# A change to a kernel

A Trainium2 kernel in Tile. Each change is traced through the code before it is run; then its result is given, and at the end why.

## The inputs

From the reference program:

~~~python
D_MODEL = 1024
BATCH = 1
SEQ = 256
DEPTH = 2
MLA_HEADS = 8
MLA_NOPE_DIM = 64
MLA_ROPE_DIM = 32
MLA_V_DIM = 64
MLA_Q_LORA = 256
MLA_KV_LORA = 128
ROPE_THETA = 10000.0
FOX_HEADS = 8
FOX_HEAD_DIM = 64
Q_BLOCK = 128
D_FF = 3584
N_EXPERTS = 8
TOP_K = 2
RMS_EPS = 1e-6
MLA_WIDTH = MLA_HEADS * MLA_V_DIM
FOX_WIDTH = FOX_HEADS * FOX_HEAD_DIM
MLA_QK_DIM = MLA_NOPE_DIM + MLA_ROPE_DIM
IN_WIDTHS = (MLA_Q_LORA, MLA_KV_LORA, MLA_ROPE_DIM, FOX_WIDTH, FOX_WIDTH, FOX_WIDTH, FOX_HEADS, D_MODEL, D_MODEL)
IN_COLS = sum(IN_WIDTHS)
N_DENSE = (DEPTH + 1) // 2
N_MOE = DEPTH // 2
kernel_name = "hybrid_mla_fox_gated_moe_adaln"
_drawn_inputs = setup_inputs
def setup_inputs(seed: int = 0) -> dict:
    key = jax.random.key(seed)
    ks = iter(jax.random.split(key, 40))
    def nrm(shape, scale):
        return jax.random.normal(next(ks), shape, jnp.float32) * scale
    def gain(shape):
        return 1.0 + nrm(shape, 0.02)
    x = nrm((BATCH, SEQ, D_MODEL), 1.0)
    c = nrm((BATCH, D_MODEL), 1.0)
    offsets = jax.random.randint(next(ks), (BATCH, 1), 0, 2048, dtype=jnp.int32)
    positions = offsets + jnp.arange(SEQ, dtype=jnp.int32)[None, :]
    return {
        "x": x,
        "c": c,
        "positions": positions,
        "ada_w": nrm((DEPTH, 2, D_MODEL, 3 * D_MODEL), 0.5 * D_MODEL ** -0.5),
        "ada_b": nrm((DEPTH, 2, 3 * D_MODEL), 0.02),
        "norm_mix_g": gain((DEPTH, D_MODEL)),
        "norm_ffn_g": gain((DEPTH, D_MODEL)),
        "w_in": nrm((DEPTH, D_MODEL, IN_COLS), D_MODEL ** -0.5),
        "b_forget": jax.random.uniform(next(ks), (DEPTH, FOX_HEADS), jnp.float32, 1.0, 4.0),
        "q_norm_g": gain((DEPTH, MLA_Q_LORA)),
        "w_uq": nrm((DEPTH, MLA_Q_LORA, MLA_HEADS * MLA_QK_DIM), MLA_Q_LORA ** -0.5),
        "kv_norm_g": gain((DEPTH, MLA_KV_LORA)),
        "w_ukv": nrm((DEPTH, MLA_KV_LORA, MLA_HEADS * (MLA_NOPE_DIM + MLA_V_DIM)), MLA_KV_LORA ** -0.5),
        "w_branch_mla": nrm((DEPTH, MLA_WIDTH, D_MODEL), MLA_WIDTH ** -0.5),
        "w_branch_fox": nrm((DEPTH, FOX_WIDTH, D_MODEL), FOX_WIDTH ** -0.5),
        "w_out": nrm((DEPTH, D_MODEL, D_MODEL), D_MODEL ** -0.5),
        "dense_w_gate": nrm((N_DENSE, D_MODEL, D_FF), D_MODEL ** -0.5),
        "dense_w_up": nrm((N_DENSE, D_MODEL, D_FF), D_MODEL ** -0.5),
        "dense_w_down": nrm((N_DENSE, D_FF, D_MODEL), D_FF ** -0.5),
        "moe_w_router": nrm((N_MOE, D_MODEL, N_EXPERTS), D_MODEL ** -0.5),
        "moe_w_gate": nrm((N_MOE, N_EXPERTS, D_MODEL, D_FF), D_MODEL ** -0.5),
        "moe_w_up": nrm((N_MOE, N_EXPERTS, D_MODEL, D_FF), D_MODEL ** -0.5),
        "moe_w_down": nrm((N_MOE, N_EXPERTS, D_FF, D_MODEL), D_FF ** -0.5),
        "final_norm_g": gain((D_MODEL,)),
    }
def setup_inputs(seed=0):
    import zlib
    import numpy as np
    out = dict(_drawn_inputs(seed))
    spreads = {}
    factors = {'norm_mix_g': 8.0,
     'norm_ffn_g': 3.563,
     'q_norm_g': 8.0,
     'kv_norm_g': 8.0,
     'final_norm_g': 2.908}
    for name, (base, spread) in spreads.items():
        noise = np.random.default_rng([zlib.crc32(name.encode()), seed]).standard_normal(out[name].shape)
        drawn = base * np.exp(spread * noise) if base else spread * noise
        out[name] = __import__('jax').numpy.asarray(drawn.astype(out[name].dtype))
    for name, factor in factors.items():
        out[name] = (out[name] * factor).astype(out[name].dtype)
    return out
~~~

## The kernel

This version passes the check below. Parts that the changes do not touch are left out, as marked.

~~~python
# ... lines 1 to 4 stand in the diff
from concourse._compat import with_exitstack
F32 = mybir.dt.float32
F32R = mybir.dt.float32r
BF16 = mybir.dt.bfloat16
I32 = mybir.dt.int32
AF = mybir.ActivationFunctionType
OP = mybir.AluOpType
AX = mybir.AxisListType
P = 128
D = 1024
KT = D // P
S = 256
NT = S // P
DEPTH = 2
# ... lines 19 to 21 left out
NE = 8
EPS = 1e-6
# ... lines 24 to 27 left out
            0.009999999776482582, 0.005623413249850273, 0.003162277629598975, 0.0017782794311642647,
            0.0010000000474974513, 0.000562341301701963, 0.0003162277571391314, 0.00017782794020604342]
C1 = 6.28125
C2 = 0.0019340515136718750
C3 = TWO_PI - C1 - C2
MAGIC = 12582912.0
# ... lines 34 to 39 stand in the diff
    if DBG is not None:
        DBG(name, ap)
class Unit:
    def __init__(self, parts, zero=None):
        self.parts = parts
        self.zero = zero
# ... lines 46 to 49 left out
def trunk(
    ctx: ExitStack,
# ... lines 52 to 57 left out
):
    nc = tc.nc
    PSUM = bass.MemoryType.PSUM
    cst = ctx.enter_context(tc.tile_pool(name="cst", bufs=1))
    wp = ctx.enter_context(tc.tile_pool(name="wp", bufs=1))
    sm = ctx.enter_context(tc.tile_pool(name="sm", bufs=2))
    ps = ctx.enter_context(tc.tile_pool(name="ps", bufs=1, space=PSUM))
    dr = ctx.enter_context(tc.tile_pool(name="dr", bufs=1, space=bass.MemoryType.DRAM))
    def pA():
        return ps.tile([P, 512], F32, tag="A", name="pA", bufs=4)
    def pB():
        return ps.tile([P, 512], F32, tag="B", name="pB", bufs=4)
    mm = nc.tensor.matmul
    act = nc.scalar.activation
# ... lines 72 to 77 stand in the diff
        def __init__(self):
            self.chunks = []
            self.items = []
            self.nd = 0
            self.ni = 0
            self.out = []
# ... lines 84 to 88 left out
            self.gates = []
        def chunk(self, loads, items):
            ch = {"loads": loads, "tile": None}
            self.chunks.append(ch)
            for k, it in enumerate(items):
                self.items.append((ch, it, k == len(items) - 1))
        def dma(self):
# ... lines 96 to 103 left out
            t = pool.tile([P, 2048], F32, tag=tag, name="raw", bufs=bufs)
            ch["tile"] = t
            for dst, src in ch["loads"]:
                nc.sync.dma_start(dst(t), src)
        def prime(self):
            for _ in range(RAW_BUFS):
                self.dma()
        def widen(self, pool, n):
# ... lines 112 to 114 left out
            for _ in range(n):
                self.dma()
        def step(self):
            with ExitStack() as order:
                for ins in self.gates:
                    order.enter_context(tc.issue_after(ins))
                self.step_()
        def step_(self):
            ch, it, last = self.items[self.ni]
# ... lines 124 to 127 left out
            else:
# ... lines 129 to 133 left out
                for dst, src in it.parts:
                    act(dst(hi), src(raw), AF.Copy)
                for dst, src in it.parts:
                    tt(dst(lo), src(raw), dst(hi), op=OP.subtract)
                self.out.append((hi, lo))
            if last:
                self.dma()
        def run_deferred(self, force=False):
            rest = []
            for n, fn in self.deferred:
                if force or n <= 0:
                    fn()
                else:
                    rest.append((n - 1, fn))
            self.deferred = rest
        def defer(self, n, fn):
# ... lines 150 to 158 stand in the diff
                take(p)
            self.held = []
        def pop(self):
            self.run_deferred()
            self.popped += 1
# ... lines 164 to 166 left out
    W = Stream()
    full = lambda n=2048: (lambda t: t[:, :n])
    grid = lambda n, k=KT, a=0, b=None: (
        lambda t: t[:, :k * n].rearrange("p (k f) -> p k f", f=n)[:, :, a:n if b is None else b])
    rows = lambda w: w.rearrange("(k p) f -> p k f", p=P)
    def chunk_ws(w, a, n=256):
        W.chunk([(grid(n, w.shape[0] // P), rows(w[:, a:a + n]))], [Unit([(full(w.shape[0] // P * n),) * 2])])
    def chunk_wm(w, a):
        for h in range(2):
            W.chunk([(grid(512, 4), rows(w[512 * h:512 * h + 512, a:a + 512]))], [Unit([(full(),) * 2])])
    def chunk_rows(w, r):
        for h in range(2):
            W.chunk([(grid(D, 2), rows(w[r + 256 * h:r + 256 * h + 256, :]))], [Unit([(full(),) * 2])])
    def chunk_in_a(l):
        chunk_ws(w_in[l], 0)
        raw_a = lambda a, b: grid(160, KT, a, b)
        raw_f = lambda t: t[:, KT * 160:KT * 168].rearrange("p (k f) -> p k f", f=8)
        dst = lambda a, b: grid(256, KT, a, b)
# ... lines 185 to 187 left out
        W.chunk([(raw_a(0, 160), rows(w_in[l][:, 256:416])), (raw_f, rows(w_in[l][:, 1952:1960]))],
                [Unit(parts, zero=dst(136, 160))])
    def chunk_lora(l):
        raw_q = lambda a, b: (lambda t: t[:, :1536].rearrange("p (k h f) -> p k h f", k=2, h=H)[:, :, :, a:b])
        dst = lambda a, b: (lambda t: t[:].rearrange("p (k h f) -> p k h f", k=2, h=H)[:, :, :, a:b])
        W.chunk([(grid(768, 2), rows(w_uq[l]))],
                [Unit([(dst(0, 96), raw_q(0, 96)), (dst(96, 112), raw_q(80, 96)), (dst(112, 128), raw_q(64, 80))])])
        W.chunk([(full(1024), w_ukv[l])],
                [Unit([(lambda t, b=b: t[:, b * 512:b * 512 + 512].rearrange("p (h f) -> p h f", f=HD),
                        grid(P, H, b * HD, b * HD + HD)) for b in range(2)])])
    def chunk_ada(l, i, j, fn):
        for h in range(2):
            W.chunk([(grid(512, 4), rows(ada_w[l, i][512 * h:512 * h + 512, j * 512:j * 512 + 512]))],
                    [Work(lambda raw, h=h: fn(raw, h))])
    xp = ctx.enter_context(tc.tile_pool(name="xp", bufs=1))
# ... lines 203 to 218 left out
    nc.gpsimd.iota(jp, pattern=[[1, P]], base=0, channel_multiplier=-1)
    ident = cst.tile([P, P], F32, name="ident")
    ts(ident, jp, 0.0, None, op0=OP.is_equal)
    ones = cst.tile([P, P], F32, name="ones")
# ... lines 223 to 236 left out
    pt = pA()
    nc.tensor.transpose(pt[:, 128:142], prm2, ident[:14, :14])
    nc.tensor.transpose(pt[:, 0:128], prm, ident)
    nc.scalar.copy(prmc2, pt[:, 128:142])
    sc = cst.tile([P, KT], F32, name="sc")
    act(sc, prmc2[:, 0:8], AF.Silu)
    nc.scalar.copy(prmc, pt[:, 0:128])
    mod = [[cst.tile([P, 24], F32, name=f"mod{l}{i}") for i in range(2)] for l in range(DEPTH)]
    gsc = [[cst.tile([P, KT], F32, name=f"gsc{l}{i}") for i in range(2)] for l in range(DEPTH)]
    gate_b = {}
    accs = {}
    def ada_acc(raw, h):
        w3 = grid(512, 4)(raw)
        if h == 0:
            accs[0] = sm.tile([P, 512], F32, tag="acc", name="acc")
        a = accs[0]
        for k in range(4):
            s_ = sc[:, 4 * h + k:4 * h + k + 1]
            if h == 0 and k == 0:
                ts(a, w3[:, k, :], s_, None, op0=OP.mult)
            else:
                stt(a, w3[:, k, :], s_, a, op0=OP.mult, op1=OP.add)
        return a
    def ada_sum(p, a, start=True):
        for b in range(4):
            mm(p[:, b:b + 1], a[:, b * P:b * P + P], ones[:, 0:1], start=start and b == 0, stop=b == 3,
               skip_group_check=True)
    def ada_cols(l, i, j, a):
        p = pA()
        ada_sum(p, a)
        ada_take(l, i, j, p)
    def ada_take(l, i, j, p):
        s = slice(4 * j, 4 * j + 4)
        pb = 24 * (2 * l + i)
        tt(mod[l][i][:, s], p[:, 0:4], prmc[:, pb + 4 * j:pb + 4 * j + 4], op=OP.add)
        if j in (2, 3):
            g0 = (96 if i == 0 else 112) + 8 * l + 4 * (j - 2)
            stt(gsc[l][i][:, 4 * (j - 2):4 * (j - 2) + 4], mod[l][i][:, s], 1.0, prmc[:, g0:g0 + 4],
                op0=OP.add, op1=OP.mult)
    def ada_first(l, i, j):
        def fn(raw, h):
            if h == 0:
                ada_acc(raw, h)
                return
# ... lines 281 to 291 stand in the diff
            a = ada_acc(raw, h)
            if h == 1 and n is None:
                W.hold(a, lambda p: ada_take(l, i, j, p), ada_sum)
            elif h == 1:
                W.defer(n, lambda: ada_cols(l, i, j, a))
        return fn
    def ada_bcast_fn(l, i, j):
        def fn(raw, h):
            a = ada_acc(raw, h)
            def take(p):
                o = (j - 4) * 512
                tt(gate_b["g"][:, o:o + 512], p, gate_b["b"][:, o:o + 512], op=OP.add)
            if h == 1:
                W.hold(a, take, lambda p, a_: mm(p, ones, a_, start=True, stop=True))
# ... lines 306 to 349 left out
    last = None
    for e in range(NE):
        for j in range(7):
# ... lines 353 to 356 left out
            last = (e, j)
# ... lines 358 to 364 left out
    pt = pB()
# ... lines 366 to 368 left out
    def rope_tables(pool):
# ... lines 370 to 372 left out
        ts(ang, kk, invc, None, op0=OP.mult)
        ts(kk, ang, 1.0 / TWO_PI, None, op0=OP.mult)
        ts(kk, kk, MAGIC, None, op0=OP.add)
        ts(kk, kk, -MAGIC, None, op0=OP.add)
        for cc in (C1, C2, C3):
            stt(ang, kk, -cc, ang, op0=OP.mult, op1=OP.add)
        ts(ang, ang, 3.1415925, -3.1415925, op0=OP.min, op1=OP.max)
        act(kk, ang, AF.Sin, scale=0.5)
        act(trig[:, 2, :], ang, AF.Sin)
        tt(kk, kk, kk, op=OP.mult)
        ts(trig[:, 0, :], kk, -2.0, 1.0, op0=OP.mult, op1=OP.add)
        ts(trig[:, 1, :], trig[:, 2, :], sgn, None, op0=OP.mult)
        nc.vector.tensor_copy(trig[64:96, 2, :], trig[64:96, 0, :])
        nc.vector.tensor_copy(trig[96:128, 2, :], trig[96:128, 1, :])
    xT = xp.tile([P, KT, S], F32, tag="xT", name="xT")
    for g in range(4):
        p = pA()
        for kk_ in range(2):
            for t in range(NT):
                k = 2 * g + kk_
                nc.tensor.transpose(p[:, kk_ * S + t * P:kk_ * S + t * P + P], xs[:, t, k * P:k * P + P], ident)
        nc.scalar.copy(xT[:, 2 * g:2 * g + 2, :], p)
# ... lines 395 to 397 left out
    class Sums:
# ... lines 399 to 402 left out
        def add(self, k):
            sq = sm.tile([P, S], F32, tag="sq", name="sq", bufs=3)
            act(sq, xT[:, k, :], AF.Square)
# ... lines 406 to 409 left out
            else:
                n = sm.tile([P, S], F32, tag="ssum", name="ssum", bufs=2)
                nc.gpsimd.tensor_tensor(n, self.t, sq, op=OP.add)
                self.t = n
        def part(self, sq, first, last):
            if first:
                self.p = pB()
# ... lines 417 to 444 stand in the diff
        v = pool.tile([P, 512], F32, tag="t1", name="rmv", bufs=1)
        r = pool.tile([P, 512], F32, tag="t0", name="rms", bufs=1)
        y = sm.tile([P, 512], F32, tag="acc", name="rmy")
        for a, b, n in spans:
            act(v[:, a:b], pss[:, a:b], AF.Identity, bias=epsc, scale=1.0 / n)
        act(r[:, :w], v[:, :w], AF.Ln)
        act(r[:, :w], r[:, :w], AF.Exp, scale=-0.5)
        tt(y[:, :w], r[:, :w], r[:, :w], op=OP.mult)
        stt(y[:, :w], y[:, :w], -0.5, v[:, :w], op0=OP.mult, op1=OP.mult)
        stt(r[:, :w], y[:, :w], 1.5, r[:, :w], op0=OP.add, op1=OP.mult)
        return r
    def modulate(l, i, pss):
        _, r = norm_of(pss, W.late_pe) if isinstance(pss, Sums) else pss
        hh = hl.tile([P, KT, S], F32R, tag="hh", name="hh")
        hL = hl.tile([P, KT, S], F32R, tag="hl", name="hL")
        for k in range(KT):
            u = sm.tile([P, S], F32, tag="u", name="u", bufs=2)
            stt(u, xT[:, k, :], gsc[l][i][:, k:k + 1], r, op0=OP.mult, op1=OP.mult)
            a = act(hh[:, k, :], u, AF.Identity, bias=mod[l][i][:, k:k + 1])
            v = stt(hL[:, k, :], u, mod[l][i][:, k:k + 1], hh[:, k, :], op0=OP.add, op1=OP.subtract)
            if k == GK:
                W.gates = [a.ins, v.ins]
        W.late_dve()
        return hh, hL
    def ws3(o, wh, wl, xh, xl, start, stop, **kw):
        mm(o, wh, xh, start=start, stop=False, **kw)
        mm(o, wh, xl, start=False, stop=False, **kw)
        mm(o, wl, xh, start=False, stop=stop, **kw)
    def wm3(o, wh, wl, xh, xl, start, stop):
        mm(o, xh, wh, start=start, stop=False)
        mm(o, xh, wl, start=False, stop=False)
        mm(o, xl, wh, start=False, stop=stop)
    def unit_ws(o, u, xh, xl, kts=KT, n=256, m0=0):
        h3 = u[0][:, :kts * n].rearrange("p (k f) -> p k f", f=n)
        l3 = u[1][:, :kts * n].rearrange("p (k f) -> p k f", f=n)
        for m in range(2):
            f = slice((m0 + m) * P, (m0 + m) * P + P)
            for k in range(kts):
                ws3(o[:, m * S:m * S + S], h3[:, k, f], l3[:, k, f], xh[:, k, :], xl[:, k, :], k == 0, k == kts - 1)
    def mixer(l, pss, router=None):
        with tc.tile_pool(name=f"me{l}", bufs=1, reuse_waits="tile") as me, \
                tc.tile_pool(name=f"mx{l}", bufs=1, reuse_waits="tile") as mx, \
                tc.tile_pool(name=f"mw{l}", bufs=2, reuse_waits="tile") as mw:
# ... lines 488 to 595 left out
            def att_s(i):
# ... lines 597 to 613 left out
                for t, (a0, a1) in enumerate(((0, 1), (1, 3))):
                    act(pr_[:, a0 * P:a1 * P], pr_[:, a0 * P:a1 * P], AF.Exp, bias=mx_[:, 2 + t:3 + t],
                        accum_out=mx_[:, 4 + t:5 + t])
# ... lines 617 to 625 left out
                pt_ = mw.tile([P, 3 * P], F32, tag="pt", name="pt", bufs=2)
# ... lines 627 to 693 left out
            for half in range(2):
                pp = []
# ... lines 696 to 710 left out
            pss = Sums((6, 7))
# ... lines 712 to 722 left out
    def dense(pss):
        with tc.tile_pool(name="ff", bufs=2, reuse_waits="tile") as fp:
            hh, hL = modulate(0, 1, pss)
            yp = [pB() for _ in range(4)]
            def down(prev, u, first, last):
                ah, al = prev
                h3 = u[0][:].rearrange("p (a f) -> p a f", f=D)
                l3 = u[1][:].rearrange("p (a f) -> p a f", f=D)
                for a in range(2):
                    for m in range(KT):
                        o = yp[m // 2][:, (m % 2) * S:(m % 2) * S + S]
                        f = slice(m * P, m * P + P)
                        ws3(o, h3[:, a, f], l3[:, a, f], ah[:, a, :], al[:, a, :],
                            first and a == 0 and m % 2 == 0, last and a == 1 and m % 2 == 1, skip_group_check=True)
            q = []
            nd = 0
            for i in range(14):
                pg, pu = pA(), pA()
                unit_ws(pg, W.pop(), hh, hL)
                sl = fp.tile([P, 512], F32, tag="sl", name="sl")
                act(sl, pg, AF.Silu)
                unit_ws(pu, W.pop(), hh, hL)
                tt(sl, sl, pu, op=OP.mult)
# ... lines 746 to 748 left out
                act(ah, sl3, AF.Copy)
                tt(al, sl3, ah, op=OP.subtract)
                q.append((ah, al))
                if (i >= 2 and i % 2 == 0) or i == 13:
                    for _ in range(2):
                        down(q.pop(0), W.pop(), nd == 0, nd == 13)
                        nd += 1
            pss2 = Sums((1, 3, 5, 7))
            for m in range(KT):
                stt(xT[:, m, :], yp[m // 2][:, (m % 2) * S:(m % 2) * S + S], mod[0][1][:, 16 + m:17 + m], xT[:, m, :],
                    op0=OP.mult, op1=OP.add)
                pss2.add(m)
            return pss2
    def moe(l, pss):
        with tc.tile_pool(name="ma", bufs=1, reuse_waits="tile") as ma, \
                tc.tile_pool(name="rx", bufs=1, reuse_waits="tile") as rx, \
# ... lines 765 to 811 stand in the diff
                oh = mv.tile([P, NT, 2 * P], F32R, tag="oh", name="oh")
                for t in range(NT):
# ... lines 814 to 837 stand in the diff
                a = e % 2
                p = pB()
                for t in range(NT):
                    mm(p[:, 0:S], oh[:, t, a * P:a * P + P], idr[:, P - t * P:P - t * P + S],
                       start=(t == 0), stop=(t == NT - 1))
                o = mv.tile([P, S], F32R, tag="oht", name="oht")
                act(o, p[:, 0:S], AF.Copy)
                OHT[e] = o
            def scatter(e, yh, yl):
                o = OHT.pop(e)
                for t in range(NT):
                    for g in range(2):
                        f = slice(g * 512, g * 512 + 512)
                        p = pB()
                        mm(p, o[:, t * P:t * P + P], yh[:, f], start=True, stop=False)
                        mm(p, o[:, t * P:t * P + P], yl[:, f], start=False, stop=True)
                        if e == 0:
                            ts(acc[:, t, f], p, comb[:, t, e:e + 1], None, op0=OP.mult)
                        else:
                            stt(acc[:, t, f], p, comb[:, t, e:e + 1], acc[:, t, f], op0=OP.mult, op1=OP.add)
            tasks = []
            Y = {}
            def proj(p, e):
                xh, xl = XG[e - e % 2]
                o = (e % 2) * P
                for half in range(2):
                    u = W.pop()
                    for k in range(4):
                        kk2 = 4 * half + k
                        wm3(p, u[0][:, k * 512:k * 512 + 512], u[1][:, k * 512:k * 512 + 512],
                            xh[:, kk2, o:o + P], xl[:, kk2, o:o + P], kk2 == 0, kk2 == KT - 1)
            def trans(a):
                p = pB()
                for k in range(4):
                    nc.tensor.transpose(p[:, k * P:k * P + P], a[:, k * P:k * P + P], ident)
                ah = mv.tile([P, 4, P], F32R, tag="ath", name="ath")
                al = mv.tile([P, 4, P], F32R, tag="atl", name="atl")
                act(ah, p, AF.Copy)
                tt(al, p[:].rearrange("p (a s) -> p a s", a=4), ah, op=OP.subtract)
                return ah, al
            def down(e, j, at):
                ah, al = at
                if j == 0:
                    Y[e] = [pB() for _ in range(2)]
                for half in range(2):
                    u = W.pop()
                    for k in range(2):
                        f = 2 * half + k
                        for g in range(2):
                            w0 = k * D + g * 512
                            wm3(Y[e][g], u[0][:, w0:w0 + 512], u[1][:, w0:w0 + 512], ah[:, f, :], al[:, f, :],
                                j == 0 and f == 0, j == 6 and f == 3)
                if j == 6:
                    yh = ma.tile([P, D], F32R, tag="yh", name="yh")
                    yl = ma.tile([P, D], F32R, tag="yl", name="yl")
                    for g in range(2):
                        f = slice(g * 512, g * 512 + 512)
                        act(yh[:, f], Y[e][g], AF.Copy)
                        tt(yl[:, f], Y[e][g], yh[:, f], op=OP.subtract)
                    Y[e] = (yh, yl)
# ... lines 898 to 906 stand in the diff
            prev = None
            for e in range(NE):
                for j in range(7):
                    pg = pA()
                    proj(pg, e)
                    at = None
# ... lines 913 to 918 stand in the diff
                    tt(sl, sl, pu, op=OP.mult)
                    if j == 6 and e % 2 == 1 and e + 1 < NE:
                        onehot(e + 1)
                        gather(e + 1)
                    if prev is not None:
                        down(prev[0], prev[1], at)
                    prev = (e, j, sl)
                    if j == 0 and e > 0:
                        onehot_t(e - 1)
                    if j == 1 and e > 0:
                        scatter(e - 1, *Y.pop(e - 1))
            at = trans(prev[2])
# ... lines 931 to 937 stand in the diff
            dbg("x2", x2)
            dbg("gb", gate_b["g"])
            fs = mo.tile([P, 4], F32, tag="fs", name="fs")
            for t in range(NT):
                tt(acc[:, t, :], acc[:, t, :], gate_b["g"], op=OP.mult)
                tt(acc[:, t, :], acc[:, t, :], x2[:, t, :], op=OP.add)
                act(x2[:, t, :], acc[:, t, :], AF.Square, accum_out=fs[:, t:t + 1])
            act(fs[:, 2:4], fs[:, 0:2], AF.Sqrt, bias=epsc, scale=1.0 / D)
            nc.vector.reciprocal(fs[:, 2:4], fs[:, 2:4])
            for t in range(NT):
                stt(acc[:, t, :], acc[:, t, :], fs[:, 2 + t:3 + t], gfin, op0=OP.mult, op1=OP.mult)
                nc.sync.dma_start(out[0, t * P:t * P + P, :], acc[:, t, :])
    rank = cst.tile([P, NT, NE], F32, name="rank")
    comb = cst.tile([P, NT, NE], F32, name="comb")
# ... lines 952 to 960 stand in the diff
    tri = cst.tile([P, P], BF16, name="tri")
    ts(tri, jp, 0.0, None, op0=OP.is_gt)
# ... lines 963 to 1013 stand in the diff
                wg = moe_w_gate[0][bass.ds(i, 1)].rearrange("o d f -> (o d) f")
                wu = moe_w_up[0][bass.ds(i, 1)].rearrange("o d f -> (o d) f")
                wd = moe_w_down[0][bass.ds(i, 1)].rearrange("o f d -> (o f) d")
                def weights(src, k):
                    t = wp.tile([P, 2048], F32, tag="raw", name="raw", bufs=RAW_BUFS)
                    nc.sync.dma_start(t[:].rearrange("p (k f) -> p k f", k=k), rows(src))
                    hi = wp.tile([P, 2048], F32R, tag="hi", name="hi", bufs=HL_BUFS)
                    lo = wp.tile([P, 2048], F32R, tag="lo", name="lo", bufs=HL_BUFS)
                    act(hi, t, AF.Copy)
                    tt(lo, t, hi, op=OP.subtract)
                    return hi, lo
                oh = mv.tile([P, NT, 2 * P], F32R, tag="oh", name="oh")
                rk = mo.tile([P, NT], F32, tag="rk", name="rk")
                ts(rk, rank[:, :, 0], float(P), None, op0=OP.subtract)
                for t in range(NT):
# ... lines 1029 to 1043 stand in the diff
                oht = mv.tile([P, S], F32R, tag="oht", name="oht")
                act(oht, p[:, 0:S], AF.Copy)
                y = [pB() for _ in range(2)]
                for j in range(7):
                    gu = []
                    for w in (wg, wu):
                        p = pA()
                        for half in range(2):
                            u = weights(w[512 * half:512 * half + 512, j * 512:j * 512 + 512], 4)
                            for k in range(4):
                                kk2 = 4 * half + k
                                wm3(p, u[0][:, k * 512:k * 512 + 512], u[1][:, k * 512:k * 512 + 512],
                                    xh[:, kk2, 0:P], xl[:, kk2, 0:P], kk2 == 0, kk2 == KT - 1)
                        gu.append(p)
                    sl = sm.tile([P, 512], F32, tag="acc", name="sl")
                    act(sl, gu[0], AF.Silu)
                    tt(sl, sl, gu[1], op=OP.mult)
                    p = pB()
                    for k in range(4):
                        nc.tensor.transpose(p[:, k * P:k * P + P], sl[:, k * P:k * P + P], ident)
                    ah = mv.tile([P, 4, P], F32R, tag="ath", name="ath")
                    al = mv.tile([P, 4, P], F32R, tag="atl", name="atl")
                    act(ah, p, AF.Copy)
                    tt(al, p[:].rearrange("p (a s) -> p a s", a=4), ah, op=OP.subtract)
                    for half in range(2):
                        r0 = j * 512 + 256 * half
                        u = weights(wd[r0:r0 + 256, :], 2)
                        for k in range(2):
                            f = 2 * half + k
                            for g in range(2):
                                w0 = k * D + g * 512
                                wm3(y[g], u[0][:, w0:w0 + 512], u[1][:, w0:w0 + 512], ah[:, f, :], al[:, f, :],
                                    j == 0 and f == 0, j == 6 and f == 3)
                yh = ma.tile([P, D], F32R, tag="yh", name="yh")
                yl = ma.tile([P, D], F32R, tag="yl", name="yl")
                for g in range(2):
                    f = slice(g * 512, g * 512 + 512)
                    act(yh[:, f], y[g], AF.Copy)
                    tt(yl[:, f], y[g], yh[:, f], op=OP.subtract)
                for t in range(NT):
                    for g in range(2):
                        f = slice(g * 512, g * 512 + 512)
                        p = pB()
                        mm(p, oht[:, t * P:t * P + P], yh[:, f], start=True, stop=False)
                        mm(p, oht[:, t * P:t * P + P], yl[:, f], start=False, stop=True)
                        stt(acc[:, t, f], p, comb[:, t, 0:1], acc[:, t, f], op0=OP.mult, op1=OP.add)
                for tab in (rank, comb):
                    mvd = mo.tile([P, NT, NE], F32, tag="mvd", name="mvd")
                    nc.vector.tensor_copy(mvd[:, :, 0:NE - 1], tab[:, :, 1:NE])
                    nc.vector.tensor_copy(tab[:, :, 0:NE - 1], mvd[:, :, 0:NE - 1])
    pss = Sums(())
    for k in range(KT):
        pss.add(k)
    pss = norm_of(pss)
    for _ in range(10):
        W.step()
    dbg("xT0", xT)
    dbg("mod00", mod[0][0][:, 0:16])
    dbg("gsc00", gsc[0][0])
    pss = mixer(0, pss)
    dbg("xT1", xT)
    pss = dense(pss)
    dbg("xT2", xT)
    rl = []
# ... lines 1108 to 1113 stand in the diff
    pss = mixer(1, pss, router)
    dbg("xT3", xT)
    hl_cm.__exit__(None, None, None)
    moe(1, pss)
_INS = ['x', 'c', 'positions', 'ada_w', 'ada_b', 'norm_mix_g', 'norm_ffn_g', 'w_in', 'b_forget', 'q_norm_g', 'w_uq',
        'kv_norm_g', 'w_ukv', 'w_branch_mla', 'w_branch_fox', 'w_out', 'dense_w_gate', 'dense_w_up', 'dense_w_down',
        'moe_w_router', 'moe_w_gate', 'moe_w_up', 'moe_w_down', 'final_norm_g']
_OUTS = [((1, 256, 1024), 'float32')]
def kernel(**inputs):
    import numpy as _np
    import concourse.bacc as _bacc
    import concourse.tile as _tile
    from concourse import mybir as _mybir
    from concourse.bass_utils import run_bass_kernel_spmd as _run
    nc = _bacc.Bacc("TRN2", target_bir_lowering=False, num_devices=1)
    arrays, args = {}, []
    for name in _INS:
        a = _np.ascontiguousarray(inputs[name])
        arrays[f"in_{name}_dram"] = a
        args.append(nc.dram_tensor(f"in_{name}_dram", a.shape, _mybir.dt.from_np(a.dtype), kind="ExternalInput").ap())
    for i, (shape, dtype) in enumerate(_OUTS):
        dt = _mybir.dt.from_np(_np.dtype(dtype))
        args.append(nc.dram_tensor(f"out_{i}_dram", shape, dt, kind="ExternalOutput").ap())
# ... lines 1137 to 1141 left out
~~~

## The check

Each version is built for the chip and then run in the instruction-level simulator with its race detector on. The run must end, and the outputs must be finite and agree with the reference within bounds. A version can fail by a data race, a semaphore race, a deadlock, NaN or inf, wrong values, a read of memory that it has not written, or a refusal by the build. The simulator fills memory that was never written with NaN and refuses most reads of bytes that still belong to an earlier tile. Tile gives a tile its slot at its first write; tiles of one tag take their slots in the order in which the code first writes them, while other ready work may be reordered; a deadlock over slots is found when the kernel is built.

## Change 1, to the kernel above

~~~diff
--- before.py
+++ after.py
@@ -1,4 +1,4 @@
-from contextlib import ExitStack
+from contextlib import ExitStack, contextmanager
 import concourse.bass as bass
 import concourse.tile as tile
 from concourse import mybir
@@ -34,6 +34,7 @@
 RAW_BUFS = 4
 RAWX_BUFS = 3
 GK = 1
+MG = 1
 HL_BUFS = 3
 DBG = None
 def dbg(name, ap):
@@ -72,6 +73,19 @@
     stt = nc.vector.scalar_tensor_tensor
     tt = nc.vector.tensor_tensor
     ts = nc.vector.tensor_scalar
+    ENG = mybir.EngineType
+    NOSYNC = mybir.DependencyInfo(mybir.DependencyClass.NoSync, mybir.DependencyReason.DATA)
+    @contextmanager
+    def in_order(*engines):
+        had = {i.name for i in nc.cur_bb.bb.instructions}
+        yield
+        last = {}
+        for i in nc.cur_bb.bb.instructions:
+            if i.name in had or i.engine not in engines:
+                continue
+            if i.engine in last:
+                tc.add_manual_dep(i, last[i.engine].name, NOSYNC, reason="in_order")
+            last[i.engine] = i
     def bcast_rows(ap, n):
         return bass.AP(tensor=ap.tensor, offset=ap.offset, ap=[[0, P]] + [list(d) for d in ap.ap][-n:])
     class Stream:
@@ -150,9 +164,9 @@
             self.deferred.append((n, fn))
         def hold(self, a, take, prod):
             self.held.append([a, take, None, prod])
-        def late_pe(self):
+        def late_pe(self, new=pA):
             for h in self.held:
-                h[2] = pA()
+                h[2] = new()
                 h[3](h[2], h[0])
         def late_dve(self):
             for a, take, p, _ in self.held:
@@ -281,11 +295,13 @@
             p = pA()
             w3 = grid(512, 4)(raw)
             for k in range(4):
-                for b in range(4):
-                    mm(p[:, b:b + 1], w3[:, k, b * P:b * P + P], sc[:, 4 + k:5 + k], start=(k == 0 and b == 0),
-                       stop=False, skip_group_check=True)
-            ada_sum(p, accs[0], start=False)
-            ada_take(l, i, j, p)
+                mm(p, sc[:, 4 + k:5 + k].to_broadcast([P, P]), w3[:, k, :], start=(k == 0), stop=False)
+            mm(p, ones, accs[0], start=False, stop=True)
+            cols = sm.tile([P, 4], F32, tag="cols", name="cols")
+            for b in range(4):
+                junk = sm.tile([P, P], F32, tag="junk", name="junk")
+                stt(junk, p[:, b * P:b * P + P], 1.0, ident, op0=OP.mult, op1=OP.mult, accum_out=cols[:, b:b + 1])
+            ada_take(l, i, j, cols)
         return fn
     def ada_fn(l, i, j, n=2):
         def fn(raw, h):
@@ -417,28 +433,34 @@
             for t in range(NT):
                 mm(self.p[:, 2 * t:2 * t + 2], sq[:, t * P:t * P + P], ones[:, 0:2], start=first and t == 0,
                    stop=last and t == NT - 1, skip_group_check=True)
-    def norm_of(sums, between=None):
+    def norm_of(sums, between=None, cols=True):
         sums.part(sums.t, not sums.direct, True)
         p = sums.p
         if between is not None:
             between()
-        v = sm.tile([P, NT], F32, tag="nv", name="nv")
-        y = sm.tile([P, NT], F32, tag="ny", name="ny")
+        v = sm.tile([P, NT, 3], F32, tag="nv", name="nv")
+        y = sm.tile([P, NT, 5], F32, tag="ny", name="ny")
         yi = sm.tile([P, NT], I32, tag="nyi", name="nyi")
-        a = sm.tile([P, NT], F32, tag="na", name="na")
-        ts(v, p[:, 0:4:2], 1.0 / D, EPS, op0=OP.mult, op1=OP.add)
-        ts(yi, v[:].bitcast(I32), 1, None, op0=OP.logical_shift_right)
-        ts(yi, yi, -1.0, float(0x5f3759df), op0=OP.mult, op1=OP.add)
-        cur = yi[:].bitcast(F32)
-        for _ in range(3):
-            tt(a, cur, cur, op=OP.mult)
-            stt(a, a, -0.5, v, op0=OP.mult, op1=OP.mult)
-            stt(y, a, 1.5, cur, op0=OP.add, op1=OP.mult)
-            cur = y
-        dg = sm.tile([P, NT * P], F32, tag="dg", name="dg", bufs=1)
-        for t in range(NT):
-            ts(dg[:, t * P:t * P + P], ident, y[:, t:t + 1], None, op0=OP.mult)
-        mm(p[:, S:2 * S], ones, dg, start=True, stop=True)
+        w = sm.tile([P, NT], F32, tag="nw", name="nw")
+        with in_order(ENG.DVE):
+            ts(v[:, :, 0], p[:, 0:4:2], 1.0 / D, EPS, op0=OP.mult, op1=OP.add)
+            ts(yi, v[:, :, 0].bitcast(I32), 1, None, op0=OP.logical_shift_right)
+            for n in (1, 2):
+                ts(v[:, :, n], v[:, :, 0], 0.25 ** n, None, op0=OP.mult)
+            ts(y[:, :, 0].bitcast(I32), yi, -1.0, float(0x5f3759df), op0=OP.mult, op1=OP.add)
+            for n in range(3):
+                for t in range(NT):
+                    c = y[:, t, n:n + 1]
+                    stt(w[:, t:t + 1], c, c, v[:, t, n:n + 1], op0=OP.mult, op1=OP.mult)
+                if n == 2:
+                    ts(y[:, :, 4], y[:, :, 2], -0.125, None, op0=OP.mult)
+                for t in range(NT):
+                    c = y[:, t, 2 * n:2 * n + 1] if n == 2 else y[:, t, n:n + 1]
+                    ts(y[:, t, n + 1:n + 2], w[:, t:t + 1], -3.0, c, op0=OP.add, op1=OP.mult)
+        y = y[:, :, 3]
+        if cols:
+            for t in range(NT):
+                mm(p[:, S + t * P:S + t * P + P], y[:, t:t + 1].to_broadcast([P, P]), ident, start=True, stop=True)
         return y, p[:, S:2 * S]
     def rms_of(pool, pss, spans):
         w = spans[-1][1]
@@ -765,47 +787,9 @@
                 tc.tile_pool(name="mo", bufs=1, reuse_waits="tile") as mo, \
                 tc.tile_pool(name="mv", bufs=2, reuse_waits="tile") as mv:
             W.widen(rx, RAWX_BUFS)
-            rc, r = norm_of(pss, W.late_pe)
-            lgs = sm.tile([P, S], F32, tag="acc", name="lgs")
-            nc.scalar.copy(lgs[0:8], rl[0][0:8, 0:S])
-            pl = pB()
-            for k in range(KT):
-                mm(pl[:, 16:24], mod[l][1][:, k:k + 1].to_broadcast([P, P]), wr[:, k, :], start=(k == 0),
-                   stop=(k == KT - 1))
-            tb = mo.tile([P, NE], F32, tag="tb", name="tb")
-            nc.vector.tensor_copy(tb, pl[:, 16:24])
-            for t in range(NT):
-                nc.tensor.transpose(pl[:, 8 * t:8 * t + 8], lgs[0:8, t * P:t * P + P], ident[:8, :8])
-            L = mo.tile([P, NT, NE], F32, tag="L", name="L")
-            for t in range(NT):
-                stt(L[:, t, :], pl[:, 8 * t:8 * t + 8], rc[:, t:t + 1], tb, op0=OP.mult, op1=OP.add)
-            routing(mo, L)
-            hT = ma.tile([P, KT, S], F32, tag="hT", name="hT")
-            for k in range(KT):
-                u = sm.tile([P, S], F32, tag="u", name="u", bufs=2)
-                stt(u, xT[:, k, :], gsc[l][1][:, k:k + 1], r, op0=OP.mult, op1=OP.mult)
-                act(hT[:, k, :], u, AF.Identity, bias=mod[l][1][:, k:k + 1])
-            W.late_dve()
+            acc = ma.tile([P, NT, D], F32, tag="acc", name="acc")
             h1 = mo.tile([P, NT, D], F32R, tag="h1", name="h1")
             h2 = mo.tile([P, NT, D], F32R, tag="h2", name="h2")
-            for t in range(NT):
-                for g in range(2):
-                    p = pA()
-                    for k in range(4):
-                        nc.tensor.transpose(p[:, k * P:k * P + P], hT[:, 4 * g + k, t * P:t * P + P], ident)
-                    o = slice(g * 512, g * 512 + 512)
-                    act(h1[:, t, o], p, AF.Copy)
-                    tt(h2[:, t, o], p, h1[:, t, o], op=OP.subtract)
-            acc = ma.tile([P, NT, D], F32, tag="hT", name="acc")
-            pp = [pB() for _ in range(2 * NT)]
-            for t in range(NT):
-                for g in range(2):
-                    for k in range(4):
-                        nc.tensor.transpose(pp[2 * t + g][:, k * P:k * P + P], xT[:, 4 * g + k, t * P:t * P + P], ident)
-            x2 = xp.tile([P, NT, D], F32, tag="xT", name="x2")
-            for t in range(NT):
-                for g in range(2):
-                    nc.scalar.copy(x2[:, t, g * 512:g * 512 + 512], pp[2 * t + g])
             XG = {}
             OHM = {}
             def onehot(e):
@@ -814,24 +798,76 @@
                     for a in range(2):
                         ts(oh[:, t, a * P:a * P + P], slot, rank[:, t, e + a:e + a + 1], None, op0=OP.is_equal)
                 OHM[e] = oh
-            def gather(e):
+            def modulated(p, xh, xl, g, n):
+                v = sm.tile([P, 2, S], F32, tag="acc", name="gv")
+                c = [(gsc[l][1][:, k:k + 1], mod[l][1][:, k:k + 1]) for k in (2 * g, 2 * g + 1)]
+                ts(v[:, 0, 0:n], p[:, 0:n], c[0][0], c[0][1], op0=OP.mult, op1=OP.add)
+                act(v[:, 1, 0:n], p[:, S:S + n], AF.Identity, scale=c[1][0], bias=c[1][1])
+                i1 = act(xh[:, 2 * g:2 * g + 2, 0:n], v[:, :, 0:n], AF.Copy)
+                i2 = tt(xl[:, 2 * g:2 * g + 2, 0:n], v[:, :, 0:n], xh[:, 2 * g:2 * g + 2, 0:n], op=OP.subtract)
+                return [i1.ins, i2.ins]
+            def gather(e, gs=range(4)):
                 oh = OHM[e]
-                xh = mv.tile([P, KT, 2 * P], F32R, tag="xh", name="xh", bufs=1)
-                xl = mv.tile([P, KT, 2 * P], F32R, tag="xl", name="xl", bufs=1)
-                XG[e] = (xh, xl)
-                for g in range(4):
+                if e not in XG:
+                    XG[e] = [mv.tile([P, KT, 2 * P], F32R, tag=n, name=n, bufs=1) for n in ("xh", "xl")]
+                xh, xl = XG[e]
+                for g in gs:
                     p = pA()
                     for a in range(2):
                         k = 2 * g + a
                         n = 0
-                        for t in range(NT):
-                            for hp in (h1, h2):
+                        for hp in (h1, h2):
+                            for t in range(NT):
                                 mm(p[:, a * S:a * S + S], hp[:, t, k * P:k * P + P], oh[:, t, :],
                                    start=(n == 0), stop=(n == 3))
                                 n += 1
-                    act(xh[:, 2 * g:2 * g + 2, :], p, AF.Copy)
-                    tt(xl[:, 2 * g:2 * g + 2, :], p[:].rearrange("p (a s) -> p a s", a=2), xh[:, 2 * g:2 * g + 2, :],
-                       op=OP.subtract)
+                    ins = modulated(p, xh, xl, g, S)
+                    if e == 0 and g == MG:
+                        W.gates = ins
+            def split1(t, g):
+                o = slice(g * 512, g * 512 + 512)
+                act(h1[:, t, o], x2[:, t, o], AF.Copy, scale=rc[:, t:t + 1])
+            def split2(t, g):
+                o = slice(g * 512, g * 512 + 512)
+                stt(h2[:, t, o], x2[:, t, o], rc[:, t:t + 1], h1[:, t, o], op0=OP.mult, op1=OP.subtract)
+            def by_tokens():
+                lgs = sm.tile([P, S], F32, tag="u", name="lgs", bufs=2)
+                nc.scalar.copy(lgs[0:8], pl[0:8, 0:S])
+                for t in range(NT):
+                    nc.tensor.transpose(pt[:, 8 * t:8 * t + 8], lgs[0:8, t * P:t * P + P], ident[:8, :8])
+                pp = []
+                for g in range(2):
+                    for t in range(NT):
+                        p = pA()
+                        for k in range(4):
+                            nc.tensor.transpose(p[:, k * P:k * P + P], xT[:, 4 * g + k, t * P:t * P + P], ident)
+                        pp.append((p, t, g))
+                X2.append(xp.tile([P, NT, D], F32, tag="xT", name="x2"))
+                for p, t, g in pp:
+                    nc.scalar.copy(X2[0][:, t, g * 512:g * 512 + 512], p)
+            X2 = []
+            pl = rl[0]
+            pt = pl[:, S:S + 24]
+            L = mo.tile([P, NT, NE], F32, tag="L", name="L")
+            with in_order(ENG.PE, ENG.Activation, ENG.DVE):
+                rc, pm = norm_of(pss, by_tokens, cols=False)
+                x2 = X2[0]
+                W.late_pe(pB)
+                for t in range(NT):
+                    stt(L[:, t, :], pt[:, 8 * t:8 * t + 8], rc[:, t:t + 1], tb, op0=OP.mult, op1=OP.add)
+                for g in range(2):
+                    for t in range(NT):
+                        split1(t, g)
+                finish, weigh = routing(mo, L, pm)
+                split2(0, 0)
+                finish()
+                onehot(0)
+                split2(1, 0)
+                gather(0, (0,))
+                split2(0, 1)
+                gather(0, (1,))
+                split2(1, 1)
+                gather(0, (2, 3))
             OHT = {}
             def onehot_t(e):
                 oh = OHM[e - e % 2]
@@ -898,9 +934,6 @@
             dbg("rank", rank)
             dbg("comb", comb)
             dbg("L", L)
-            dbg("hT", hT)
-            onehot(0)
-            gather(0)
             dbg("xh", XG[0][0])
             dbg("xl", XG[0][1])
             dbg("oh", OHM[0])
@@ -913,6 +946,10 @@
                     if prev is not None:
                         at = trans(prev[2])
                     sl = sm.tile([P, 512], F32, tag="acc", name="sl")
+                    if e == 0 and j == 0:
+                        with tc.issue_after(W.gates[1]):
+                            W.late_dve()
+                            weigh()
                     act(sl, pg, AF.Silu)
                     pu = pA()
                     proj(pu, e)
@@ -931,7 +968,7 @@
             onehot_t(NE - 1)
             down(prev[0], prev[1], at)
             scatter(NE - 1, *Y.pop(NE - 1))
-            overflow(ma, mo, mv, h1, h2, acc)
+            overflow(ma, mo, mv, h1, h2, acc, modulated)
             gfin = mv.tile([P, D], F32, tag="xh", name="gfin", bufs=1)
             nc.scalar.dma_start(gfin, bcast_rows(final_norm_g, 1))
             dbg("acc", acc)
@@ -952,9 +989,10 @@
     ovf = cst.tile([1, 1], I32, name="ovf")
     slot = cst.tile([P, P], F32, name="slot")
     nc.gpsimd.iota(slot, pattern=[[1, P]], base=0, channel_multiplier=0, allow_small_or_imprecise_dtypes=True)
-    eio = cst.tile([P, NT, NE], F32, name="eio")
-    nc.gpsimd.iota(eio, pattern=[[0, NT], [1, NE]], base=0, channel_multiplier=0,
+    before = cst.tile([P, NT, NE, NE], F32, name="before")
+    nc.gpsimd.iota(before, pattern=[[0, NT], [-1, NE], [1, NE]], base=0, channel_multiplier=0,
                    allow_small_or_imprecise_dtypes=True)
+    ts(before, before, 0.0, 1.0, op0=OP.is_ge, op1=OP.add)
     idr = cst.tile([P, 3 * P], F32R, name="idr")
     nc.gpsimd.memset(idr[:].bitcast(F32), 0.0)
     nc.scalar.activation(idr[:, P:2 * P], ident, AF.Copy)
@@ -963,51 +1001,48 @@
     onb = cst.tile([P, P], BF16, name="onb")
     nc.vector.memset(onb, 1.0)
     wr = cst.tile([P, KT, NE], F32, name="wr")
+    tb = cst.tile([P, NE], F32, name="tb")
     nc.scalar.dma_start(wr, moe_w_router[0].rearrange("(k p) e -> p k e", p=P))
     gate_b["g"] = cst.tile([P, D], F32, name="gateb")
     gate_b["b"] = gate_b["g"]
     nc.scalar.dma_start(gate_b["g"], bcast_rows(ada_b[1, 1, 2 * D:3 * D], 1))
-    def routing(mo, L):
-        tag = lambda n: mo.tile([P, NT, NE], F32, tag=n, name=n)
-        m = mo.tile([P, NT, 4], F32, tag="rm", name="rm")
-        bc = lambda i: m[:, :, i:i + 1].to_broadcast([P, NT, NE])
-        red = lambda i, src, op: nc.vector.tensor_reduce(m[:, :, i:i + 1], src, axis=AX.X, op=op)
-        sel = []
-        cur = L
-        for n in range(2):
-            a, b, k = tag(f"ra{n}"), tag(f"rb{n}"), tag(f"rk{n}")
-            red(n, cur, OP.max)
-            tt(a, cur, bc(n), op=OP.is_lt)
-            stt(b, a, 100.0, eio, op0=OP.mult, op1=OP.add)
-            red(2, b, OP.min)
-            tt(k, eio, bc(2), op=OP.is_equal)
-            sel.append(k)
-            if n == 0:
-                c2 = tag("rc")
-                stt(c2, k, -3e38, L, op0=OP.mult, op1=OP.add)
-                cur = c2
-        tt(m[:, :, 2:3], m[:, :, 1:2], m[:, :, 0:1], op=OP.subtract)
-        act(m[:, :, 3:4], m[:, :, 2:3], AF.Exp)
-        ts(m[:, :, 2:3], m[:, :, 3:4], 1.0, None, op0=OP.add)
-        nc.vector.reciprocal(m[:, :, 2:3], m[:, :, 2:3])
-        tt(m[:, :, 3:4], m[:, :, 3:4], m[:, :, 2:3], op=OP.mult)
-        msk = mo.tile([P, NT, NE], BF16, tag="msk", name="msk")
-        tt(msk, sel[0], sel[1], op=OP.add)
-        p = pB()
+    def routing(mo, L, p):
+        tag = lambda n, w=NE, dt=F32: mo.tile([P, NT, w], dt, tag=n, name=n)
+        four = lambda n: mo.tile([P, NT, NE, NE], F32, tag=n, name=n)
+        gt, ge = four("rgt"), four("rge")
+        lo_ = L[:].rearrange("p t (o e) -> p t o e", o=1).to_broadcast([P, NT, NE, NE])
+        le_ = L[:].rearrange("p t (e o) -> p t e o", o=1).to_broadcast([P, NT, NE, NE])
+        tt(gt, lo_, le_, op=OP.is_gt)
+        tt(ge, lo_, le_, op=OP.is_ge)
+        tt(gt, gt, ge, op=OP.add)
+        tt(gt, gt, before, op=OP.is_ge)
+        n = tag("rn")
+        nc.vector.tensor_reduce(n, gt, axis=AX.X, op=OP.add)
+        msk = tag("msk", NE, BF16)
+        ts(msk, n, 2.0, None, op0=OP.is_lt)
         mm(p[:, 0:8], tri, msk[:, 0, :], start=True, stop=True)
         mm(p[:, 8:16], onb, msk[:, 0, :], start=True, stop=False)
         mm(p[:, 8:16], tri, msk[:, 1, :], start=False, stop=True)
         mm(p[:, 16:24], onb, msk[:, 0, :], start=True, stop=False)
         mm(p[:, 16:24], onb, msk[:, 1, :], start=False, stop=True)
-        nc.vector.tensor_reduce(m[:, 0, 0:1], p[:, 16:24], axis=AX.X, op=OP.max)
-        nc.vector.tensor_copy(ovf, m[0:1, 0, 0:1])
-        tt(comb, sel[0], bc(2), op=OP.mult)
         a = tag("rd")
-        tt(a, sel[1], bc(3), op=OP.mult)
-        tt(comb, comb, a, op=OP.add)
         ts(a, msk, -1000.0, 1000.0, op0=OP.mult, op1=OP.add)
-        tt(rank, a, p[:, 0:16].rearrange("p (t e) -> p t e", t=NT), op=OP.add)
-    def overflow(ma, mo, mv, h1, h2, acc):
+        def finish():
+            return tt(rank, a, p[:, 0:16].rearrange("p (t e) -> p t e", t=NT), op=OP.add).ins
+        def weigh():
+            m = tag("rm", 3)
+            bc = lambda i: m[:, :, i:i + 1].to_broadcast([P, NT, NE])
+            nc.vector.tensor_reduce(m[:, :, 0:1], L, axis=AX.X, op=OP.max)
+            tt(comb, L, bc(0), op=OP.subtract)
+            act(comb, comb, AF.Exp)
+            tt(comb, comb, msk, op=OP.mult)
+            nc.vector.tensor_reduce(m[:, :, 1:2], comb, axis=AX.X, op=OP.add)
+            nc.vector.reciprocal(m[:, :, 1:2], m[:, :, 1:2])
+            tt(comb, comb, bc(1), op=OP.mult)
+            nc.vector.tensor_reduce(m[:, 0, 2:3], p[:, 16:24], axis=AX.X, op=OP.max)
+            nc.vector.tensor_copy(ovf, m[0:1, 0, 2:3])
+        return finish, weigh
+    def overflow(ma, mo, mv, h1, h2, acc, modulated):
         cnt = nc.values_load(ovf[0:1, 0:1], min_val=0, max_val=S)
         with tc.If(cnt > P):
             with tc.For_i(0, NE, 1) as i:
@@ -1029,15 +1064,17 @@
                     ts(oh[:, t, 0:P], slot, rk[:, t:t + 1], None, op0=OP.is_equal)
                 xh = mv.tile([P, KT, 2 * P], F32R, tag="xh", name="xh", bufs=1)
                 xl = mv.tile([P, KT, 2 * P], F32R, tag="xl", name="xl", bufs=1)
-                for k in range(KT):
+                for g in range(4):
                     p = pB()
-                    n = 0
-                    for t in range(NT):
-                        for hp in (h1, h2):
-                            mm(p[:, 0:P], hp[:, t, k * P:k * P + P], oh[:, t, 0:P], start=(n == 0), stop=(n == 3))
-                            n += 1
-                    act(xh[:, k, 0:P], p[:, 0:P], AF.Copy)
-                    tt(xl[:, k, 0:P], p[:, 0:P], xh[:, k, 0:P], op=OP.subtract)
+                    for a in range(2):
+                        k = 2 * g + a
+                        n = 0
+                        for t in range(NT):
+                            for hp in (h1, h2):
+                                mm(p[:, a * S:a * S + P], hp[:, t, k * P:k * P + P], oh[:, t, 0:P],
+                                   start=(n == 0), stop=(n == 3))
+                                n += 1
+                    modulated(p, xh, xl, g, P)
                 p = pB()
                 for t in range(NT):
                     mm(p[:, 0:S], oh[:, t, 0:P], idr[:, P - t * P:P - t * P + S], start=(t == 0), stop=(t == NT - 1))
@@ -1108,6 +1145,10 @@
     def router(k):
         if k == 0:
             rl.append(pB())
+            for n in range(KT):
+                mm(rl[0][:, S + 16:S + 24], mod[1][1][:, n:n + 1].to_broadcast([P, P]), wr[:, n, :], start=(n == 0),
+                   stop=(n == KT - 1))
+            nc.vector.tensor_copy(tb, rl[0][:, S + 16:S + 24])
         u = sm.tile([P, S], F32, tag="u", name="u", bufs=2)
         ts(u, xT[:, k, :], gsc[1][1][:, k:k + 1], None, op0=OP.mult)
         mm(rl[0][0:8, 0:S], wr[:, k, :], u, start=(k == 0), stop=(k == KT - 1))
~~~

### Trace

1. Hunks in order.
   - The import gains `contextmanager`; `MG = 1` is new.
   - `in_order` chains new instructions per engine with NoSync edges.
   - `late_pe` takes a tile factory.
   - `ada_first` computes one 512-wide row product and takes its diagonal into `cols` (new sm tags `cols`, `junk`).
   - `norm_of` is rewritten over `v[P,NT,3]`, `y[P,NT,5]`, `w`; `dg` goes.
   - The `moe` head changes: `hT` goes, `acc` gets its own tag, `h1`/`h2` are split from `x2*rc`, modulation moves after the gather, and late PSUM tiles move to tag B.
   - `late_dve` and `weigh` move to e=0, j=0.
   - `overflow` gets `modulated`; `before` replaces `eio`; `tb` moves to cst.
   - `routing` is rewritten, and `router(0)` computes `tb` in `rl[0]`.

2. `ada_first`. `mm(p, sc[...].to_broadcast([P, P]), w3[:, k, :], start=(k == 0), stop=False)` gives, in every row m, the sum over partitions of sc·w at 512 columns, which is one bank. The closing `mm(p, ones, accs[0], start=False, stop=True)` adds the first half, and the single start clears the bits once. `cols[:, b]` is the sum over f of p[:, 128b+f]·ident, so partition q gets column 128b+q. That is the value the narrow matmuls gave. Each stt has one PSUM input and `ident` from SBUF. `ada_take` reads `p[:, 0:4]`, and all four columns of `cols` are written. The result rests on `accum_out` of this instruction summing; the Trainium skill does not state that reduction for it.

3. Is the Newton arithmetic right? Let z0=y0. At n=0, z1=(v·z0²−3)z0=−2y1. At n=1, v/4·z1²=v·y1², so z2=(…−3)z1=4y2. At n=2, v/16·z2²=v·y2², and y[4]=−0.125·z2, so y[3]=−0.125·z2(w−3)=−0.5·y2(v·y2²−3)=y3. The `v` columns 1 and 2 hold 0.25 and 0.0625 times v. Columns 0 to 4 of `y` fit its 5 entries, and each is written before its read. The bitcasts keep 4-byte elements. With `cols=True` the output is sum_k y[k]·ident[k,n]=y[n] in columns S..2S, two closed groups. This closes.

4. Does `in_order` create a cycle or drop an edge? Each edge runs from an instruction to an earlier one on the same engine in traced order. The inner DVE block inside `norm_of` adds the same edges again, in the same direction. The edges are NoSync, in addition to the tracked data dependencies; nothing printed shows them replacing those. Traced-order chains stay acyclic unless a slot needs a later release, checked next.

5. Slots of tag B (4). On entering `moe`, `rl[0]` and the `Sums` tile are live. `ada_bcast_fn` serves j=4 and j=5, so two holds are expected, and `W.late_pe(pB)` takes the other two. Does anything need a fifth before `late_dve`? `routing` uses `pm`, the upper half of the `Sums` bank; gather and `proj` use `pA`; `trans` is skipped because `prev` is None at j=0. `rl[0]` is last read by the L stt, and the held tiles are freed by `W.late_dve()`. The first `trans` is at j=1. No cycle.

6. Slots of sm tag `acc` (2). The held sums can fill both. `lgs` comes before `late_pe` and now uses tag `u`, so it does not wait for them. The first `gv` comes after `late_pe`, whose matmuls release the sums. Four `gv` tiles rotate, each freed by its own final `tt`. This closes.

7. Tags A and xT. `by_tokens` opens four `pA` tiles, transposes all 16 blocks of `xT`, and only then creates `x2` in the `xT` slot. The copies release the A tiles, and gather g=0 follows in program order. No later line reads `xT` from this slot: the new L and h paths use `x2` and `rl`.

8. Could `W.pop` in the first `proj` add a hold with `h[2]` None before `late_dve`? Such a hold would have had no later `late_pe` in the old code either, and `gate_b["g"]` would have been incomplete. Items after these are expert weights. The stream-building lines are left out; the printed order gives no such hold.

9. PSUM groups. In `router(0)`, `rl[0][:, S+16:S+24]` completes 8 matmuls, then `tb` is copied, then the `[0:8, 0:S]` group starts. By the Trainium skill's page on PSUM, a start clears bits, not data, so `tb`'s source survives whatever the copy's timing; same-bank PE and DVE accesses are serialized by dependency. The transposes into `pt` columns 0..15 come after the logits group has closed and `lgs` has been copied. In `routing`, columns 0:8, 8:16 and 16:24 are three closed groups in sequence. The mean-square columns 0:4 were read earlier in `norm_of`.

10. Is `mod[1][1][:, 0:8]` written when `router(0)` reads it? The router already needs `gsc[1][1]`, written for j=2 and 3. The shift columns come from j=0 and 1; the lines that queue them are left out. An ascending j order would have them earlier. Not decided by printed code, but nothing points against it.

11. Routing. gt+ge is 2, 1 or 0 for L[o] above, equal to or below L[e]. `before` is iota o−e, turned into 2 for o≥e and 1 for o<e. So o counts when it is strictly greater, or equal with a lower index; itself scores 1 against 2 and does not count. `n < 2` is the top two with the old tie rule. Operands have three free dimensions, as `dst(lo)` in `chunk_lora` has. `comb` is exp(L−max)·msk over its sum, which is the two-way softmax. `rank` is written by `finish()` before `onehot(0)`.

12. Gather. `split1` covers h1 for all t,g. `split2(0,0)` and `(1,0)` precede g=0 and 1, which read columns 0..511; `split2(0,1)` and `(1,1)` precede g=2,3 with columns 512..1023. `split2` subtracts h1 from the same product x2·rc, so h1+h2 carries it. Modulation is per feature and k=2g, 2g+1 matches the p halves. Empty slots now hold the shift instead of 0; these rows stay finite and the one-hot scatter drops them. The DVE read of `p[:, 0:n]` and the ACT read of `p[:, S:S+n]` share a bank, which the Trainium skill says collides even for reads; they are accesses to one PSUM tile by two engines, which are serialized. In `overflow` the halves S:S+P are written by a=1 before `modulated` reads them.

13. Gates. At g==1 `W.gates` becomes the ACT and DVE instructions of gather 0, both traced before the first expert `pop`. `issue_after(W.gates[1])` gives DVE edges backwards only. `weigh` runs before `scatter(0)` reads `comb` and before `overflow` reads `ovf`. `pm` column 16:24 still belongs to the live `Sums` tile.

14. Space. `dg` (1024 B) leaves against `junk` (2×512 B); `rgt`, `rge` and `before` are 512 B each while `eio`, `ra*`, `rb*` and the like go; `acc` replaces `hT` at equal size. Growth is small.

15. Weighing. The riskiest new access is the early read of the shift in `router(0)`, not decided by printed code. Next are the held tiles in tag B, closed by `W.late_dve()` before the first `trans`. The accumulator form of stt is the remaining legality question. No fault follows from a printed line, so the forecast is a pass.

Verdict before the run: it passes the check (chance of passing: 77 in 100).

### Result

The version passed the check.

## Why change 1 passed

A near version deadlocked:

~~~text
DeadlockException: Deadlock detected!
Tile raw_7546 (needed by I-7547, InstDMACopy from kernel.py::121) is waiting for a slot of tag 'rawx' of pool 'rx' (bufs=3); all of that tag's slots are held by raw_7294, raw_7296, raw_7298.
Tile raw_7457 (needed by I-7458, InstDMACopy from kernel.py::121) is waiting for a slot of tag 'raw' (without tag= or offset=, a tile's tag is its name) of pool 'wp' (bufs=4); all of that tag's slots are held by raw_6990, raw_7069, raw_7140, raw_7211.
Tile lgs_7306 (needed by I-7307, InstTensorCopy from kernel.py::835) is waiting for a slot of tag 'acc' of pool 'sm' (bufs=2); all of that tag's slots are held by acc_6069, acc_6248.
[cut]
~~~

From that version to this one:

~~~diff
--- before.py
+++ after.py
@@ -832,5 +832,5 @@
                 stt(h2[:, t, o], x2[:, t, o], rc[:, t:t + 1], h1[:, t, o], op0=OP.mult, op1=OP.subtract)
             def by_tokens():
-                lgs = sm.tile([P, S], F32, tag="acc", name="lgs")
+                lgs = sm.tile([P, S], F32, tag="u", name="lgs", bufs=2)
                 nc.scalar.copy(lgs[0:8], pl[0:8, 0:S])
                 for t in range(NT):
~~~

The tightest place is the two slots of `sm` tag "acc" when `moe` begins. Two accumulators made by `ada_acc` are still held there: the message names `acc_6069` and `acc_6248`. They are released only after `W.late_pe(pB)` issues the matmuls that read them.

This change moves that call behind `norm_of(pss, by_tokens, cols=False)`, while `by_tokens` allocates `lgs` inside it. The whole block stands in `in_order(ENG.PE, ENG.Activation, ENG.DVE)`. With `lgs` under "acc", its ScalarE copy waits for a slot. The transposes of `lgs` wait for that copy, and the held sums' matmuls come later in the PE chain, so the slots never free. The message shows `lgs_7306` waiting on "acc" with both slots held by those tiles; the `raw` and `rawx` waits are likely downstream.

`lgs = sm.tile([P, S], F32, tag="u", name="lgs", bufs=2)` breaks the circle. The printed "u" tiles, such as the router's, are consumed by instructions that do not need `late_pe`. The first `gv` under "acc" comes after `W.late_pe(pB)`.

In the kernel before the change, `norm_of(pss, W.late_pe)` put those matmuls ahead of `lgs`, so "acc" was safe there. The rule comes from the code's order and the message.

The trace in hindsight. The forecast was right. Step 6 decided it: `lgs` "now uses tag `u`, so it does not wait" for the held sums, and the first `gv` follows `late_pe`. It says the sums "can fill both" slots, which the near run's message confirms. It does not spell out the PE chain that makes the wait circular.

Step 4 left slot cycles to later steps; the result settles that none remains. Step 2's doubt about `accum_out` and the forecast's doubt about its legality are settled for build and simulator only; the chip is not run.

Steps 8 and 10 rested on left-out lines that queue the stream; step 5's two holds did too, and the message's two held tiles fit it.

To carry over. When a change delays the call that releases held tiles and chains engines in traced order, list every tile of the same tag first written before that call. Check that none needs a slot which only a later instruction in the chain can free.
